# A change to a kernel

A Trainium2 kernel in raw Bass. Each change is traced through the code before it is run; then its result is given, and at the end why.

## The inputs

From the reference program:

~~~python
D_MODEL = 1024
BATCH = 1
SEQ = 512
DEPTH = 2
N_MIXERS = 2
D_FF = 4 * D_MODEL
NORM_EPS = 1e-6
GLA_HEADS = 4
GLA_DK = D_MODEL // 2 // GLA_HEADS
GLA_DV = D_MODEL // GLA_HEADS
GLA_GATE_RANK = 16
GLA_TAU = 16.0
GLA_CHUNK = 64
GLA_IN = 2 * GLA_HEADS * GLA_DK + 2 * D_MODEL + GLA_GATE_RANK
DIFF_HEADS = 8
DIFF_DH = D_MODEL // DIFF_HEADS // 2
DIFF_DV = 2 * DIFF_DH
DIFF_IN = 3 * D_MODEL
ROPE_THETA = 500000.0
ROPE_DIM = DIFF_DH // 4
Q_BLOCK = 128
N_GLA = (DEPTH + 1) // 2
N_DIFF = DEPTH // 2
DEPTH_2 = 1
CHUNK = 64
A_HEADS = 4
A_HEAD_DIM = 128
A_WIDTH = A_HEADS * A_HEAD_DIM
A_KV_RANK = 128
IDX_HEADS = 8
IDX_DIM = 64
TOPK_MAX = 256
B_HEADS = 4
B_KEY_DIM = 128
B_VAL_DIM = 128
B_WIDTH = B_HEADS * B_VAL_DIM
B_FORGET = B_HEADS * B_KEY_DIM
D_MIX = A_WIDTH + B_WIDTH
REL_BUCKETS = 32
REL_MAX_DIST = 256
DEEPNORM_ALPHA = (2.0 * DEPTH_2) ** 0.25
DEEPNORM_BETA = (8.0 * DEPTH_2) ** -0.25
LN_EPS = 1e-5
RMS_EPS = 1e-6
_drawn_inputs = setup_inputs
def setup_inputs(seed=0):
    out = dict(first_inputs(seed))
    for name, value in second_inputs(seed + 1).items():
        if name != "x":
            out[name + "_2"] = value
    return out
def setup_inputs(seed=0):
    import zlib
    import numpy as np
    out = dict(_drawn_inputs(seed))
    spreads = {}
    factors = {'gla_b_a': 4.622,
     'gla_b_r': 8.0,
     'gla_norm_g': 5.562,
     'diff_subln_g': 5.791,
     'w_uk_2': 3.377,
     'kv_norm_g_2': 8.0,
     'rel_bias_2': 8.0,
     'lb_logits_2': 5.344,
     'hgrn_norm_g_2': 5.994,
     'ln_b_2': 2.869}
    for name, (base, spread) in spreads.items():
        noise = np.random.default_rng([zlib.crc32(name.encode()), seed]).standard_normal(out[name].shape)
        drawn = base * np.exp(spread * noise) if base else spread * noise
        out[name] = __import__('jax').numpy.asarray(drawn.astype(out[name].dtype))
    for name, factor in factors.items():
        out[name] = (out[name] * factor).astype(out[name].dtype)
    return out
~~~

## The kernel

This version passes the check below. Parts that the changes do not touch are left out, as marked.

~~~python
import math
from contextlib import ExitStack
import numpy as np
import concourse.bass as bass
from concourse import mybir
F = mybir.dt.float32
R = mybir.dt.float32r
I32 = mybir.dt.int32
U32 = mybir.dt.uint32
ALU = mybir.AluOpType
ACT = mybir.ActivationFunctionType
AX = mybir.AxisListType
P = 128
T = 512
# ... lines 15 to 24 left out
C2 = float(np.float32(int((TWO_PI - C1) * 2 ** 22) / 2.0 ** 22))
C3 = TWO_PI - C1 - C2
VEC = {"n00": (0, 8), "n01": (8, 8), "n10": (16, 8), "n11": (24, 8), "fin": (32, 8),
       "ada_b": (40, 96), "b_a": (136, 4), "b_r": (140, 8), "gla_g": (148, 2), "sub_g": (150, 1),
# ... lines 29 to 36 stand in the diff
BLOCKS = 231
ORDER_2 = ([("iq", j) for j in range(4)] + [("ik", 0), ("c", 0)]
           + [(n, h) for h in range(2) for n in ("f", "q", "i")] + [("qa", 0), ("f", 2), ("q", 2), ("i", 2), ("qa", 1)]
           + [("f", 3), ("q", 3), ("i", 3), ("qa", 2), ("ga", 0), ("gb", 0), ("qa", 3), ("gb", 1), ("ga", 1)]
           + [("gb", 2), ("gb", 3), ("ga", 2), ("ga", 3)])
SLOT_2 = {k: n for n, k in enumerate(ORDER_2)}
TICK_FIRST = 26
KORDER_2 = (4, 5, 6, 7, 0, 1, 2, 3)
class Signals:
# ... lines 46 to 58 left out
    def done(self, name, *key):
        stage = self.STAGES.get(name.split("_")[0])
        of = f"{stage}_{self.engine}" if stage else name
        self.order += 1
        return self.count_up(of, name, key, 1, self.engine, self.order)
    def landed(self, name, *key):
        return self.count_up("dma_" + name, name, key, 16, "", 0)
# ... lines 66 to 70 left out
    def at(self, name, *key):
        return (name, key) + self.table.get((name, key), ("", 0, "", 0))
# ... lines 73 to 78 left out
    def wait_ge(self, *events):
        if not self.real:
            return
        for name, key, of, value, engine, order in events:
            assert value > 0, (name, key)
            if value <= self.value.get(of, 0) or engine and order <= self.order.get(engine, 0):
                continue
            self.op.wait_ge(self.sig.sem(of), value)
            self.value[of] = value
            if engine:
                self.order[engine] = order
class Ring:
    def __init__(self, sig, bufs, *first):
        self.sig, self.bufs, self.place, self.n, self.ends, self.first = sig, bufs, {}, 0, {}, first
    def begin(self):
        self.n, self.ends = 0, {}
    def take(self, key, *ends):
        i = self.n % len(self.bufs)
        self.n += 1
        self.place[key] = i
        before, self.ends[i] = self.ends.get(i, self.first), ends
        return self.bufs[i], [self.sig.at(*e) for e in before]
# ... lines 101 to 107 stand in the diff
def raw_of(b):
    return b if b < FIRST else b % 3
def slot_of(b):
# ... lines 111 to 113 left out
FOURTH = (MLP0 + 3, DIFF + 3, MLP1 + 3, TWO + 3)
BANKS.update({DIFF_WO + 2: 4, DIFF_WO + 3: 5})
BANK = [BANKS.get(b, "turns" if b in THIRD or b in FOURTH else b % 2) for b in range(TWO_WO)]
# ... lines 117 to 126 left out
HALF = (slice(0, T // 2), slice(T // 2, T))
# ... lines 128 to 172 left out
def build(nc, D, out):
    ctx = ExitStack()
    with ctx:
        sig = Signals(lambda n: ctx.enter_context(nc.semaphore(n)))
        at, done, landed = sig.at, sig.done, sig.landed
        def sb(name, shape, dt=F, c=ctx):
            return c.enter_context(nc.sbuf_tensor("sb_" + name, shape, dt))
# ... lines 180 to 185 left out
        CB = sb("CB", [P, 1024])
        with ExitStack() as place:
            Wl = sb("Wl", [P, 4, 8, 128], R, place)
        sb("three_of_Wl", [P, 3072])
        con = sb("con", [P, NCON])
        RAW = sb("RAW", [P, 3, 1024])
        vec = sb("vec", [P, NVEC])
        ones = sb("ones", [P, 128])
        MOD = sb("MOD", [P, 2, 48])
# ... lines 195 to 202 stand in the diff
        TMD = sb("TMD", [P, 2, T])
        hgs = sb("hgs", [P, 4])
        lst, lmv = sb("lst", [P, 4, 12]), sb("lmv", [P, 4, 4])
        PS = ctx.enter_context(nc.psum_tensor("PS", [P, 8, T], F))
        ada_ctx, gla_ctx, diff_ctx, third_ctx, later_ctx = (ExitStack() for _ in range(5))
        ARW = sb("ARW", [P, 3, 1024], c=ada_ctx)
        with gla_ctx:
            qd, ki, ksT, sct = (sb(n, [P, 2, T], c=gla_ctx) for n in ("qd", "ki", "ksT", "sct"))
            gvT, rg = sb("vT", [P, 2, 4, 256], c=gla_ctx), sb("rg", [P, 2, 2, T], c=gla_ctx)
# ... lines 212 to 219 stand in the diff
        with ExitStack() as place:
            sb("before_fourth", [P, 1536], c=place)
            W5h, W5l = (sb(n, [P, 8, 128], R, place) for n in ("W5h", "W5l"))
        with diff_ctx:
            dvT = sb("dvT", [P, 3, 4, 128], c=diff_ctx)
            RC, RSn = sb("ropec", [P, T], c=diff_ctx), sb("ropes", [P, T], c=diff_ctx)
            QK = sb("QK", [P, 2, 2, T], c=diff_ctx)
            WK = sb("WK", [P, 16, T], c=diff_ctx)
# ... lines 228 to 230 left out
            posi = sb("posi", [P, T], I32, c=diff_ctx)
        OV = lambda x, n: x[:, 2 * n:2 * n + 2, :].rearrange("p a (c m) -> p (a c) m", m=128)
        WH = [Wh[:, n] for n in range(3)] + [OV(Oh, n) for n in range(4)] + [W3h[:], W5h[:]]
        WL = [Wl[:, n] for n in range(3)] + [OV(Ol, n) for n in range(4)] + [W3l[:], W5l[:]]
        CPS = PS[:, 0:2, :].rearrange("p a t -> p (a t)")
        flat = lambda x: x.rearrange("p a t -> p (a t)")
        RAWS = [RAW[:, n, :] for n in range(3)] + [flat(x[:]) for x in (qd, ki, ksT, sct)]
        AW = [ARW[:, n, :] for n in range(3)] + [flat(x) for n in range(2) for x in (gvT[:, n], rg[:, n])]
# ... lines 239 to 244 stand in the diff
        cT, ctok = sb("cT", [P, T]), sb("ctok", [P, 4, 128])
        with later_ctx:
# ... lines 247 to 252 stand in the diff
        dec = sb("dec2", [P, 4, 8])
        lb2 = sb("lb2", [P, 7, 4])
        st = sb("st2", [P, 16, 4])
        wuk, wuv = sb("wuk", [P, 4, 128]), sb("wuv", [P, 4, 128])
        scr = nc.dram_tensor("scr", (4, 128, 640), F, kind="Internal").ap()
# ... lines 258 to 260 left out
        bank = lambda b: TB.buf(("turns", b)) if BANK[b] == "turns" else PS[:, BANK[b], :]
        ada_buf = lambda s: s % 11 if s < 16 else (s - 16) % 3
        ada_before = lambda s: s - 11 if s < 16 else 11 + s - 16 if s < 19 else s - 3
        half = lambda b, s: PS[:, 4, HALF[1]] if s and b in SPLIT else bank(b)[:, HALF[s]]
# ... lines 265 to 271 stand in the diff
        G456 = Ring(sig, [PS[:, i, :] for i in (4, 5, 6)])
        TA = Ring(sig, [TMA[:, i, :] for i in range(5)])
# ... lines 274 to 276 left out
        WA = Ring(sig, [WK[:, i, :] for i in range(13)])
# ... lines 278 to 281 left out
        SG = Ring(sig, [SSQ[:], RS[:], FB[:, 5, :]])
        PT = Ring(sig, [FB[:, i, :] for i in range(2, 5)] + [x[:, 3, :] for x in (SH, vT)])
        IX = Ring(sig, [x[:, h, :] for h in (2, 3) for x in (K, Q)])
        rings = (IX, SG, TB, G45, G456, TA, TD, TP, WA, WP, WD, FR, PB, PT)
# ... lines 286 to 291 stand in the diff
        lb, oml, noml = lb2[:, 4, :], lb2[:, 5, :], lb2[:, 6, :]
        SL = {1: (0, 256), 2: (256, 384), 3: (640, 512)}
# ... lines 294 to 296 left out
        TOK = [slice(i * 128, (i + 1) * 128) for i in range(4)]
        LNG, LNB = SEL[:, 0:1024], MKP[:, 0:1024]
        Y = [x[:, n:n + 2, :].rearrange("p a t -> p (a t)") for x in (Bc, SH) for n in (0, 2)]
        TBIAS = [SEL[:, 0:T], SEL[:, T:2 * T], FB[:, 0, :], FB[:, 1, :]]
        SCALE = 128.0 ** -0.5
        gates_of = {25: MOD[:, 0, 16:24], 121: MOD[:, 1, 16:24], 33: MOD[:, 0, 40:48], 129: MOD[:, 1, 40:48]}
        gate_mod = {25: (0, 16), 121: (1, 16), 33: (0, 40), 129: (1, 40)}
        tri = C("tri").unsqueeze(1).to_broadcast([P, 4, 128])
# ... lines 305 to 311 stand in the diff
        for g in range(4):
            PLAN += [(D["w1_0"][g * 8 + c], 128) for c in range(8)] + [(D["w2_0"][g * 8 + c], 128) for c in range(8)]
        for h in range(8):
            PLAN += [(D["diff_in"][j], 128) for j in (h, 8 + h, 16 + h)]
        PLAN += [(D["diff_wo"][j], 128) for j in range(8)]
        for g in range(4):
            PLAN += [(D["w1_1"][g * 8 + c], 128) for c in range(8)] + [(D["w2_1"][g * 8 + c], 128) for c in range(8)]
        where = {"iq": D["in_iq"], "c": D["in_c"], "qa": D["in_q"], "ga": D["in_ag"], "q": D["in_b"], "f": D["in_b"][4:8],
                 "i": D["in_b"][8:12], "gb": D["in_b"][12:16]}
        PLAN += [(D["in_ik"], 72) if n == "ik" else (where[n][j], 128) for n, j in ORDER_2]
        PLAN += [(D["wo_2"][slot_of(TWO_WO + j) if j < 3 else j], 128) for j in range(8)]
        def sync_program(e):
            def weights(b):
# ... lines 325 to 329 left out
                e.op.dma_start(RAWS[raw_of(b)][:, 0:8 * m], src).then_inc(*landed(f"raw{raw_of(b)}", b))
            def ada(s):
                if s >= 11:
                    e.wait_ge(at("mod", *ADA_TILES[ada_before(s)]))
                e.op.dma_start(AW[ada_buf(s)], D["ada"][ADA_TILES[s]]).then_inc(*landed(f"ada{ada_buf(s)}", s))
# ... lines 335 to 338 left out
            def bias_table(h):
                ap = scr[h]
                skew = bass.AP(tensor=ap.tensor, offset=ap.offset + 127, ap=[[639, 128], [1, 512]])
                e.op.dma_start(TBIAS[h], skew).then_inc(*landed(f"bias{h}", h))
            e.op.dma_start(CB[0:1, :], D["c"]).then_inc(*landed("c"))
            xT = D["xT"].rearrange("(c p) t -> p c t", p=P)
            for n in range(4):
                e.op.dma_start(X[:, 2 * n:2 * n + 2, :], xT[:, 2 * n:2 * n + 2, :]).then_inc(*landed(f"x{n}", n))
                if n == 1:
                    e.op.dma_start(vec[:], D["vec"]).then_inc(*landed("vec"))
            for j in range(8):
                ada(2 * j)
                ada(2 * j + 1)
                if j == 0:
                    weights(1)
# ... lines 354 to 360 stand in the diff
                weights(b)
            for b in range(FIRST, MLP0):
                slot(b)
            e.wait_ge(at("proj", MLP0 - 1), at("o_lo", GLA_WO, 7))
            e.op.dma_start(posi[:], D["pos"].to_broadcast([P, T])).then_inc(*landed("pos"))
            e.op.dma_start(lamb[:], D["lam"].to_broadcast([P, 256])).then_inc(*landed("lam"))
# ... lines 367 to 369 left out
            e.op.dma_start(hot, D["hot"]).then_inc(*landed("hot"))
# ... lines 371 to 373 left out
            e.op.dma_start(wuk[:], D["w_uk"].rearrange("p (h r) -> p h r", h=4)).then_inc(*landed("wuk"))
            e.op.dma_start(wuv[:], D["w_uv"].rearrange("p (h r) -> p h r", h=4)).then_inc(*landed("wuv"))
            for b in range(MLP1, TWO):
                if MLP1 + 8 <= b < MLP1 + 13:
                    h = b - MLP1 - 8
                    e.wait_ge(at("rel_copy", h))
                    if h < 4:
                        e.op.dma_start(scr[h][:, 0:512], TA.buf(("rel", h))).then_inc(*landed(f"scr{h}", h))
                    else:
                        e.op.dma_start(scr.rearrange("h p n -> p h n")[:, :, 512:640],
                                       four(TA.buf(("rel", h)))).then_inc(*landed(f"scr{h}", h))
                slot(b)
            for n in range(30):
                if n == 4:
                    e.wait_ge(at("ik_row"))
                    e.op.dma_start(ik[64:128, :], ik[0:64, :]).then_inc(*landed("ik"))
# ... lines 390 to 404 left out
            for n, to in enumerate((LNG, LNB)):
                ap = D["ln"]
                e.op.dma_start(to, bass.AP(tensor=ap.tensor, offset=ap.offset + n * 1024,
                                           ap=[[0, 128], [1, 1024]])).then_inc(*landed("ln", n))
            for b in range(TWO_WO + 2, BLOCKS):
                slot(b)
            for i in range(4):
                for f in range(2):
                    fs = slice(f * T, (f + 1) * T)
                    e.wait_ge(at("y", i, f))
                    e.op.dma_start(out[TOK[i], fs], Y[i][:, fs]).then_inc(*landed("out", i, f))
            e.wait_ge(at("out", 3, 1))
        def pe_program(e):
            mm = e.op.matmul
# ... lines 419 to 425 left out
            def add_k(b, k, rhs, first, last):
                hi, lo = rhs
# ... lines 428 to 431 left out
                ins = mm(to[0:m, :], WL[si][:, k, 0:m], hi[:, k, :], start=False, stop=last)
                if last:
                    ins.then_inc(*done("proj", b))
            def add_half(b, k, rhs, s):
                hi, lo = rhs
                si, to, ts = slot_of(b), half(b, s), HALF[s]
# ... lines 438 to 440 left out
                ins = mm(to, WL[si][:, k, :], hi[:, k, ts], start=False, stop=k == 7)
# ... lines 442 to 486 left out
            def turned(to, src, n=4):
                for i in range(n):
                    ins = e.op.transpose(to[:, i * 128:(i + 1) * 128], src[:, i * 128:(i + 1) * 128], ident)
# ... lines 490 to 500 left out
            def sum_over_rows(key, src, ready, banks=TB):
                to, free = banks.take(key, ("rows_ln", key))
                e.wait_ge(ready, *free)
                mm(to, ones[:], src, start=True, stop=True).then_inc(*done("rows", key))
# ... lines 505 to 510 left out
            for n in range(2):
                ins = mm(PS[:, n, :], ones[0:1, :], CB[0:1, n * T:(n + 1) * T], start=True, stop=True)
            ins.then_inc(*done("c_row"))
            busy(8)
            for j in range(8):
                e.wait_ge(at("sq", 0, j))
                mm(PS[:, 7, :], ones[:], TA.buf(("sq", 0, j)), start=j == 0, stop=j == 7).then_inc(*done("stat", 0, j))
            busy(16)
            for j in range(8):
# ... lines 520 to 526 left out
                    open_block(j + 2)
                    for k in range(j + 1):
                        add_k(j + 2, k, (Hh, Hl), k == 0, False)
# ... lines 530 to 537 stand in the diff
                e.wait_ge(at("evac_d", GLA + 6 * h + 2), at("evac_d", GLA + 6 * h + 3), *free)
                for t in range(4):
                    ts = slice(t * 128, (t + 1) * 128)
                    ins = mm(to[:, ts], ki[:, b, ts], qd[:, b, ts], start=True, stop=True)
                ins.then_inc(*done("g_sc", h))
            def gla_states(h, n0):
# ... lines 544 to 547 left out
                for par in range(2):
                    e.wait_ge(*free[par])
                    lo = 64 * par
                    for n in [n for n in ns if n % 2 == par]:
                        w = (n - n0) // 2 * 256
                        ins = mm(to[par][:, w:w + 256], four(ksT[:, b, :])[lo:lo + 64, n // 2, :],
                                 gvT[:, b][lo:lo + 64, n // 2, :], start=True, stop=True)
                    ins.then_inc(*done("g_kv", h, n0, par))
            def gla_out(h):
# ... lines 557 to 560 left out
                else:
                    e.wait_ge(at("evac_a", 5), at("g_min", 0))
                for v in range(2):
                    vs = slice(v * 128, (v + 1) * 128)
                    for t in range(4):
                        to = PS[:, 6 + v, t * 128:(t + 1) * 128]
                        mm(to, gvT[:, b, t, vs], sct[:, b, t * 128:(t + 1) * 128], start=True, stop=False)
                        for n in (2 * t, 2 * t + 1):
                            if n > 0:
                                u = 64 * (n % 2)
                                ins = mm(to[:, u:u + 64], GS[:, n - 1, vs], qd[:, b, n * 64:(n + 1) * 64],
                                         start=False, stop=n % 2 == 1)
                ins.then_inc(*done("g_o", h))
            def gla_tick(n):
                for kind, a, step in due(GLA_TASKS, n):
                    if kind == "v":
                        to, free = TB.take(("gv",) + a, ("g_v",) + a)
                        e.wait_ge(at("evac_a", GLA + 6 * a[0] + a[1]), at("con"), *free)
# ... lines 579 to 636 left out
            def diff_scores(h, *blocks):
                e.wait_ge(at("d_rope", h, 0), at("d_rope", h, 1))
                for i in blocks:
# ... lines 640 to 646 left out
                    for m in range(2):
                        r = slice(64 * m, 64 * m + 64)
                        ins = mm(SCORES(h, i)[:, m, :], QK[r, b, 0, i * 128:(i + 1) * 128], QK[r, b, 1, 0:L], start=True,
                                 stop=True)
                ins.then_inc(*done("d_sc", h, blocks[-1]))
            def diff_turn(h, *blocks):
# ... lines 653 to 655 left out
                for i in blocks:
                    e.wait_ge(at("d_p", h, i))
                    ins = turned(to[:, 384:] if i == 0 else to, WA.buf(("p1", h, i)), i + 1)
                ins.then_inc(*done("d_pt", h, blocks[0]))
            def diff_weigh(h, i):
# ... lines 661 to 664 left out
                for s in range(i + 1):
                    ins = mm(PS[:, 7, i * 128:(i + 1) * 128], dvT[:, h % 3, s, :], src[:, s * 128:(s + 1) * 128],
# ... lines 667 to 702 left out
            def diff_out(blocks, *ks):
                for k in ks:
                    e.wait_ge(at("o_lo", DIFF_WO, k))
# ... lines 706 to 741 left out
            open_block(DIFF_WO + 3)
# ... lines 743 to 745 left out
            for j in range(4, 7):
                project(DIFF_WO + j, (Oh, Ol))
            last_block(DIFF_WO + 7, 3)
            def rel_bias(b):
# ... lines 750 to 761 stand in the diff
                L = 128 * (i + 1)
                for e8 in heads:
                    r = slice(64 * (e8 % 2), 64 * (e8 % 2) + 64)
                    to, free = G456.take(("ix", i, e8), ("ix_relu", i, e8))
                    e.wait_ge(at("evac_a", TWO + 3), at("ik"), *free)
                    mm(to[:, 0:L], IQ[r, e8 // 2, i * 128:(i + 1) * 128], ik[r, 0:L], start=True,
                       stop=True).then_inc(*done("ix", i, e8))
            def index_step(step):
                if step == 1:
                    to, free = TB.take("iw", ("iwt",))
                    e.wait_ge(at("evac_a", TWO + 4), *free)
                    for i in range(4):
                        ins = e.op.transpose(to[:, i * 8:(i + 1) * 8], FB[64:72, 1, i * 128:(i + 1) * 128],
                                             ident[64:72, 64:72])
                    ins.then_inc(*done("iw"))
                index_scores((step + 1) // 2, range(0, 4) if step % 2 else range(4, 8))
            def level(h, lv):
# ... lines 779 to 785 left out
                for t in range(4):
                    ts = slice(t * 128, (t + 1) * 128)
                    ins = mm(to[:, ts], left[:, ts], right[:, ts], start=True, stop=True)
                ins.then_inc(*done("r_lev", h, lv))
            def rec_step(h, step):
# ... lines 791 to 804 left out
                elif step == 7:
                    to, free = zip(*(G456.take(("rst", h, par), ("r_copy", h, par)) for par in range(2)))
                    e.wait_ge(at("r_ks", h), at("i_v", h))
                    for par in range(2):
                        e.wait_ge(*free[par])
                        lo = 64 * par
                        for n in [n for n in range(7) if n % 2 == par]:
                            ins = mm(to[par][:, n // 2 * 128:(n // 2 + 1) * 128],
                                     four(TA.buf(("b2", h)))[lo:lo + 64, n // 2, :],
                                     four(vT[:, h, :])[lo:lo + 64, n // 2, :], start=True, stop=True)
                        ins.then_inc(*done("r_kv", h, par))
                elif step == 8:
# ... lines 817 to 819 left out
                    for t in range(4):
                        to = PS[:, 7, t * 128:(t + 1) * 128]
                        mm(to, four(vT[:, h, :])[:, t, :], SH[:, h, t * 128:(t + 1) * 128], start=True, stop=False)
                        for n in (2 * t, 2 * t + 1):
                            if n > 0:
# ... lines 825 to 829 left out
                                ins = mm(to[:, u:u + 64], S2[:, n - 1, :], Q[:, h, n * 64:(n + 1) * 64],
# ... lines 831 to 834 left out
            def att_logits(h, *blocks):
                for i in blocks:
                    L = 128 * (i + 1)
# ... lines 838 to 842 left out
                    ins = mm(to[:, 0:L], K[:, h, i * 128:(i + 1) * 128], cT[:, 0:L], start=True, stop=True)
# ... lines 844 to 849 left out
            def att_weigh(h, i):
# ... lines 851 to 855 left out
                for s in range(i + 1):
                    ins = mm(PS[:, 7, i * 128:(i + 1) * 128], ctok[:, s, :],
# ... lines 858 to 926 left out
            def rows_low(i, f, k, last):
                to, (_, wl) = rows_bank(i, f), rows_weights(f, k)
                e.wait_ge(*(at("w_lo", b) for b in range(TWO_WO + 4 * f, TWO_WO + 4 * f + 4)))
                ins = mm(four(to), Oh[:, k, TOK[i]], wl, start=False, stop=last, skip_group_check=True)
# ... lines 931 to 953 left out
        def act_program(e):
# ... lines 955 to 1098 left out
            def gla_tick(n):
                for kind, a, step in due(GLA_TASKS, n):
                    if kind == "v":
# ... lines 1102 to 1104 left out
                        act(gvT[:, h % 2, :, v * 128:(v + 1) * 128], four(TB.buf(("gv",) + a)),
                            ACT.Copy).then_inc(*done("g_v", *a))
                    elif kind == "ks":
                        e.wait_ge(at("g_kt", a))
                        core_free(a)
                        act(ksT[:, a % 2, :], TB.buf(("gk", a)), ACT.Copy).then_inc(*done("g_ks", a))
# ... lines 1111 to 1123 left out
            def gla_evac(b):
                h, j = divmod(b - GLA, 6)
                if j < 2:
                    copied(b, ("gv", h, j), ("g_vt", h, j))
                elif j > 3:
                    v = j - 4
# ... lines 1130 to 1137 stand in the diff
            gla_evac(6)
            gates_first(0)
            w_hi(FIRST + 1)
# ... lines 1141 to 1158 left out
            def hidden(first, g, c):
# ... lines 1160 to 1162 left out
                act(to, bank(b), ACT.Relu).then_inc(*done("evac_a", b))
                e.wait_ge(at("evac_a", b))
# ... lines 1165 to 1178 left out
            def rel_copies(step):
                h = step - 5
                if 0 <= h <= 4:
                    to, free = TA.take(("rel", h), (f"scr{h}", h))
                    e.wait_ge(at("rel_pe", h), *free)
                    act(to, TB.buf(("rel", h)), ACT.Copy).then_inc(*done("rel_copy", h))
# ... lines 1185 to 1215 left out
            def diff_copy(h, i):
                to, free = WA.take(("pT", h, i), ("d_o", h, i))
                L = 256 if i == 1 else T
                e.wait_ge(at("d_pt", h, i), *free)
                act(to[:, 0:L], TB.buf(("dp", h, i))[:, 0:L], ACT.Copy).then_inc(*done("d_pT", h, i))
            def diff_values(h):
# ... lines 1222 to 1224 left out
                act(dvT[:, h % 3], four(TB.buf(("dv", h))), ACT.Copy).then_inc(*done("d_v", h))
            def diff_square(h):
# ... lines 1227 to 1229 left out
                act(on, PS[:, 7, :], ACT.Copy).then_inc(*done("d_on", h))
# ... lines 1231 to 1256 left out
            for n in range(24):
                h, j = divmod(n, 3)
                if j < 2:
                    to, free = WA.take(("q", h, j), ("d_turn", h, j), ("d_q2", h, j))
                    e.wait_ge(at("proj", DIFF + n), *free)
                    act(to, bank(DIFF + n), ACT.Copy, scale=0.125 if j == 0 else 1.0).then_inc(*done("evac_a", DIFF + n))
# ... lines 1263 to 1278 left out
            diff_high(6)
            w_hi(DIFF_WO + 3)
            diff_copy(7, 1)
# ... lines 1282 to 1287 stand in the diff
            mlp(MLP1, 3, lambda c: rel_copies(c + 1))
            border(4)
            e.wait_ge(at("wuv"))
            act(wuv[:], wuv[:], ACT.Copy, scale=1.0 / ALPHA).then_inc(*done("wuv_s"))
            act(hgs[:], V("hg_g", 0, 4), ACT.Copy, scale=1.0 / ALPHA).then_inc(*done("hg_s"))
            def index_relu(i, heads):
                L = 128 * (i + 1)
# ... lines 1295 to 1305 left out
            def rec_step(h, step):
# ... lines 1307 to 1317 left out
                elif step == 6:
                    to, free = TA.take(("b2", h), ("r_kv", h, 1))
                    e.wait_ge(at("r_kt", h), *free)
                    act(to, TB.buf(("rk", h)), ACT.Copy).then_inc(*done("r_ks", h))
                elif step == 7:
                    for par in range(2):
# ... lines 1324 to 1329 left out
                        act(S2[:, par:par + 2 * m - 1:2, :],
                            G456.buf(("rst", h, par))[:, 0:m * 128].rearrange("p (n w) -> p n w", w=128),
                            ACT.Copy).then_inc(*done("r_copy", h, par))
                elif step == 8:
                    on, free = TA.take(("ron", h), ("r_ob", h))
                    e.wait_ge(at("r_o", h), *free)
                    act(on, PS[:, 7, :], ACT.Copy).then_inc(*done("r_on", h))
# ... lines 1337 to 1475 left out
        def dve_program(e):
            tt, ts, stt = e.op.tensor_tensor, e.op.tensor_scalar, e.op.scalar_tensor_tensor
# ... lines 1478 to 1485 left out
            def ada(s):
                layer, t = ADA_TILES[s]
                w, col = AW[ada_buf(s)], MOD[:, layer, t:t + 1]
# ... lines 1489 to 1522 left out
            def h_low(i, j, s):
                to, hi = Hl[:, j, HALF[s]], Hh[:, j, HALF[s]].bitcast(F)
# ... lines 1525 to 1552 left out
            def o_lo(stage, k, src, before=None):
# ... lines 1554 to 1602 left out
            def gla_states(h, n0):
                for n in range(n0, min(n0 + 4, 7)):
                    src = G45.buf(("gst", h, n0, n % 2))[:, (n - n0) // 2 * 256:((n - n0) // 2 + 1) * 256]
                    e.wait_ge(at("g_kv", h, n0, n % 2))
                    if n == 0:
                        if h:
                            e.wait_ge(at("g_o", h - 1))
                        e.op.tensor_copy(GS[:, 0, :], src).then_inc(*done("g_state", h, 0))
                    else:
                        e.wait_ge(at("g_state", h, n - 1), at("g_dec", h))
                        stt(GS[:, n, :], GS[:, n - 1, :], gdec[:, h, n:n + 1], src, ALU.mult,
                            ALU.add).then_inc(*done("g_state", h, n))
            def gla_norm(h):
# ... lines 1616 to 1619 left out
                for v in range(2):
                    stt(on[v], PS[:, 6 + v, :], V("gla_g", v), s1, ALU.mult, ALU.mult).then_inc(*done("g_x", h, v))
# ... lines 1622 to 1626 left out
            def gla_tick(n):
                for kind, a, step in sorted(due(GLA_TASKS, n), key=lambda task: (task[0], task[2]) != ("head", 2)):
# ... lines 1629 to 1636 left out
                    elif kind == "head" and step == 3 and a == 3:
                        s1 = TA.buf(("gs", 3, 0))
                        e.wait_ge(at("g_sq", 3, 1))
                        tt(s1, s1, TA.buf(("gs", 3, 1)), ALU.add).then_inc(*done("g_ss_last"))
# ... lines 1641 to 1644 left out
                    elif kind == "r":
                        h, v = a
                        b = GLA + 6 * h + 4 + v
                        e.wait_ge(at("s_inv", b), at("evac_a", b))
# ... lines 1649 to 1652 left out
            def gla_evac(b):
                h, j = divmod(b - GLA, 6)
                if j == 2:
                    kst, free = TD.take(("kst", h), ("g_kt", h))
                    e.wait_ge(at("proj", b), at("g_ek", h), *free)
                    tt(kst, bank(b), EX[:, h % 2, 2, :], ALU.mult).then_inc(*done("g_kst", h))
                    core_free(h)
                    tt(ki[:, h % 2, :], bank(b), EX[:, h % 2, 1, :], ALU.mult).then_inc(*done("evac_d", b))
                elif j == 3:
                    e.wait_ge(at("proj", b), at("g_eb", h))
                    core_free(h)
                    stt(qd[:, h % 2, :], bank(b), 128.0 ** -0.5, EX[:, h % 2, 0, :], ALU.mult,
# ... lines 1665 to 1670 stand in the diff
            gates_then(0)
            w_lo(FIRST + 2)
            for b in (3, 4, 6, 5):
# ... lines 1674 to 1691 left out
            def hidden(first, g, c):
                b, r = first + 16 * g + c, TA.buf(("relu", first + 16 * g + c))
                q, free = TD.take(("q", b), ("o_lo", first + 16 * g, c))
                e.wait_ge(at("evac_a", b), *free)
# ... lines 1696 to 1700 left out
            def angles(step):
                ang, nn = WK[:, 0, :], WK[:, 1, :]
                if step == 1:
# ... lines 1704 to 1706 left out
                    ts(ang, ang, C("freq"), None, ALU.mult).then_inc(*done("ang_mid", 1))
                    e.wait_ge(at("ang_mid", 1))
                    ts(nn, ang, 1.0 / TWO_PI, 12582912.0, ALU.mult, ALU.add).then_inc(*done("ang_mid", 2))
                    e.wait_ge(at("ang_mid", 2))
                    ts(nn, nn, -12582912.0, None, ALU.add).then_inc(*done("ang_mid", 3))
                elif step == 2:
                    for n, c in enumerate((C1, C2, C3)):
                        e.wait_ge(at("ang_mid", 3 + n))
                        stt(ang, nn, -c, ang, ALU.mult, ALU.add).then_inc(*done("ang_mid", 4 + n))
                elif step == 3:
                    e.wait_ge(at("ang_mid", 6))
                    ts(ang, ang, 3.1415925, -3.1415925, ALU.min, ALU.max).then_inc(*done("ang"))
                    e.wait_ge(at("ang"))
                    stt(nn, ang, -1.0, ang, ALU.mult, ALU.max).then_inc(*done("ang_mid", 7))
                    e.wait_ge(at("ang_mid", 7))
                    ts(nn, nn, -1.0, math.pi / 2, ALU.mult, ALU.add).then_inc(*done("ang2"))
                elif step == 4:
# ... lines 1724 to 1727 left out
                    e.op.reduce_sum(lam2[:, 0:2], l4[:, :, 0, :], axis=AX.X).then_inc(*done("lam_sum"))
# ... lines 1729 to 1786 left out
            def diff_rope(h, j):
# ... lines 1788 to 1795 left out
                tt(QK[:, h % 2, j, :], WP.buf(("q2", h, j)), q3, ALU.add).then_inc(*done("d_rope", h, j))
            def diff_scaled(h):
                on = WA.buf(("on", h))
                e.wait_ge(at("d_rs", h), at("subg"))
                stt(on, on, subg, WA.buf(("sq", h)), ALU.mult, ALU.mult).then_inc(*done("d_y", h))
# ... lines 1801 to 1850 left out
            diff_low(6)
            w_lo(DIFF_WO + 3)
# ... lines 1853 to 1859 stand in the diff
            mlp(MLP1, 3, lambda c: lower_bounds(c + 1))
            border(4, MLP1)
            def index_add(i, heads):
                L = 128 * (i + 1)
                for e8 in heads:
                    b1 = IX.buf(("ix", i, e8))
                    e.wait_ge(at("ix_relu", i, e8), at("iwt"))
                    if e8 == 0:
                        ts(sel[i], b1[:, 0:L], iwt[:, i, 0:1], 0.0, ALU.mult, ALU.add).then_inc(*done("ix_add", i, 0))
                    else:
                        e.wait_ge(at("ix_add", i, e8 - 1))
                        stt(sel[i], b1[:, 0:L], iwt[:, i, e8:e8 + 1], sel[i], ALU.mult,
                            ALU.add).then_inc(*done("ix_add", i, e8))
                    if e8 == 7:
                        e.wait_ge(at("ix_add", i, 7))
                        tt(sel[i][:, L - 128:L], sel[i][:, L - 128:L], C("adm"), ALU.add).then_inc(*done("top", i, -1))
            def top(i, r):
# ... lines 1877 to 1880 left out
                if r == 15:
                    e.wait_ge(at("top", i, r))
                    ts(MK[i], sel[i], -3.3e38, -1.0, ALU.is_le, ALU.add).then_inc(*done("mask_1", i))
                    e.wait_ge(at("mask_1", i))
                    ts(MK[i], MK[i], NEG, None, ALU.mult).then_inc(*done("mask", i))
# ... lines 1886 to 1922 left out
            def att_logits(h, *blocks):
                for i in blocks:
                    L = 128 * (i + 1)
# ... lines 1926 to 2037 left out
        def pool_program(e):
# ... lines 2039 to 2060 left out
            def from_middle(h, *lvs):
                for lv in lvs:
                    half = LEVELS[lv]
                    full = lambda x: x.rearrange("p (n c) -> p n c", c=2 * half)
# ... lines 2065 to 2067 left out
                    tt(full(f), full(Bc[:, h, :]), ref, ALU.subtract).then_inc(*done("r_f", h, lv))
# ... lines 2069 to 2074 left out
            def rec_step(h, step):
# ... lines 2076 to 2083 left out
                elif step == 4:
# ... lines 2085 to 2088 left out
                    tt(chunks(b1), b3, b3[:, :, 63:64].to_broadcast([P, 8, 64]), ALU.subtract).then_inc(*done("r_tl", h))
# ... lines 2090 to 2093 left out
                elif step == 7:
                    d, free = TP.take(("ds", h), ("r_state", h, 6))
                    e.wait_ge(at("r_copy", h, 1), at("r_dec", h), *free)
                    for n in range(1, 7):
# ... lines 2098 to 2102 left out
                        tt(S2[:, n, :], d[:, 0:128], S2[:, n, :], ALU.add).then_inc(*done("r_state", h, n))
# ... lines 2104 to 2116 left out
def shape_constants():
    con = np.zeros((P, NCON), np.float32)
    def put(name, a):
        o, n = CON[name]
        con[:, o:o + n] = a
    s, t = np.arange(P)[:, None], np.arange(P)[None, :]
    put("ident", (s == t))
    put("tri", (s // 64 == t // 64) & (s <= t))
    put("scan", np.broadcast_to((np.arange(T) % 64 != 0).astype(np.float32), (P, T)))
    lev = [(s // (2 * h) == t // (2 * h)) & (s // h % 2 == 0) & (t // h % 2 == 1) for h in LEVELS] + [s == t]
    put("lev", np.concatenate(lev, axis=1))
    put("adm", np.where(t // 64 <= s // 64, 0.0, FILL))
# ... lines 2129 to 2134 stand in the diff
    nf = np.maximum(n, 1).astype(np.float32)
    large = 8 + (np.log(nf / np.float32(8)) / np.float32(math.log(32.0)) * np.float32(8)).astype(np.int32)
    buck = np.where(rel > 0, 16, 0) + np.where(n < 8, n, np.minimum(large, 15))
    hot = (np.arange(32)[:, None] == buck[None, :]).astype(np.float32)
    return con, hot
def tiles(w, cols=128):
    w = np.ascontiguousarray(w)
    n = w.shape[1] // cols
    return np.ascontiguousarray(w.reshape(8, P, n, cols).transpose(2, 1, 0, 3)).reshape(n, P, 8 * cols)
def layout(i):
    col = lambda v: np.ascontiguousarray(v).reshape(-1, P).T
    a = {k: np.asarray(v) for k, v in i.items()}
    con, hot = shape_constants()
# ... lines 2148 to 2162 stand in the diff
        d[f"w2_{l}"] = np.concatenate([tiles(a["mlp_w2"][l][r * 1024:(r + 1) * 1024]) for r in range(4)])
    d["diff_in"] = tiles(a["diff_w_in"][0])
    d["diff_wo"] = tiles(a["diff_w_o"][0])
    d["lam"] = np.ascontiguousarray(a["diff_lambda"][0].reshape(1, 256))
    w = a["w_in_2"][0]
    d["in_q"] = tiles(w[:, 0:512])
    d["in_c"] = tiles(w[:, 512:640])
    d["in_iq"] = tiles(w[:, 640:1152])
    d["in_ik"] = tiles(w[:, 1152:1224], 72)[0]
    d["in_ag"] = tiles(w[:, 1224:1736])
# ... lines 2173 to 2179 stand in the diff
def kernel(**inputs):
    import concourse.bacc as bacc
    from concourse.bass_utils import run_bass_kernel_spmd
    nc = bacc.Bacc("TRN2", target_bir_lowering=False, num_devices=1, dynamic_dma_scratch_size=2048)
    arrays = layout(inputs)
    D = {k: nc.dram_tensor(k, v.shape, mybir.dt.from_np(v.dtype), kind="ExternalInput").ap() for k, v in arrays.items()}
    out = nc.dram_tensor("y", (T, 1024), F, kind="ExternalOutput").ap()
    build(nc, D, out)
    r = run_bass_kernel_spmd(nc, [arrays], core_ids=[0])
    return np.ascontiguousarray(r.results[0]["y"]).reshape(1, T, 1024)
~~~

## The check

Each version is built for the chip and then run in the instruction-level simulator with its race detector on. The run must end, and the outputs must be finite and agree with the reference within bounds. A version can fail by a data race, a semaphore race, a deadlock, NaN or inf, wrong values, a read of memory that it has not written, or a refusal by the build. The simulator fills memory that was never written with NaN and refuses most reads of bytes that still belong to an earlier tile.

## Change 1, to the kernel above

~~~diff
--- before.py
+++ after.py
@@ -29,8 +29,8 @@
        "kv_g": (151, 1), "hg_g": (152, 4), "lb": (156, 8)}
 NVEC = 164
 CON = {"scan": (0, 512), "lev": (512, 7 * 128), "ident": (1408, 128), "tri": (1536, 128),
-       "adm": (1664, 128), "cau": (1792, 128), "freq": (1920, 1)}
-NCON = 1921
+       "adm": (1664, 128), "cau": (1792, 128), "freq": (1920, 1), "stack": (1921, 6)}
+NCON = 1927
 ROT = [n ^ 8 if n < 16 else n for n in range(32)]
 LEVELS = (32, 16, 8, 4, 2, 1)
 GLA, GLA_WO, MLP0, DIFF, DIFF_WO, MLP1, TWO, TWO_WO = 1, 25, 33, 97, 121, 129, 193, 223
@@ -101,7 +101,7 @@
     def buf(self, key):
         return self.bufs[self.place.get(key, 0)]
 def block_size(b):
-    return 16 if b == 0 else 72 if b == TWO + 4 else 128
+    return 48 if b == 0 else 72 if b == TWO + 4 else 128
 FIRST = 7
 BANKS = {0: 0, 1: 2, 2: 3, 3: 4, 4: 5, 5: 6, 6: 1}
 THIRD = {MLP0 + 2: 7, DIFF + 2: 7, DIFF_WO + 3: 8, MLP1 + 2: 9, TWO + 2: 9}
@@ -195,8 +195,8 @@
         SC = sb("SC", [P, 4, 8])
         nbr = sb("nbr", [P, 8])
         epsb = sb("epsb", [P, 2])
-        relb = sb("relb", [32, 4])
-        rb = sb("rb", [32, 4, 128])
+        relb = sb("relb", [64, 4])
+        rb = sb("rb", [64, 4, 128], R)
         SSQ = sb("SSQ", [P, T])
         RS = sb("RS", [P, T])
         TMA = sb("TMA", [P, 5, T])
@@ -212,8 +212,7 @@
             GS = sb("S", [P, 7, 256], c=gla_ctx)
             EX = sb("EX", [P, 2, 3, T], c=gla_ctx)
             gdec = sb("dec", [P, 4, 8], c=gla_ctx)
-            al = sb("al", [16, T], c=gla_ctx)
-            wa2 = sb("wa2", [16, T], c=gla_ctx)
+            als, wa2s = (sb(n, [48, T], R, gla_ctx) for n in ("als", "wa2s"))
         with third_ctx:
             sb("before_third", [P, 26 * 256], c=third_ctx)
             W3h, W3l = (sb(n, [P, 8, 128], R, third_ctx) for n in ("W3h", "W3l"))
@@ -239,6 +238,7 @@
         exf = EX[:].rearrange("p a b t -> p (a b t)")
         AW += [exf[:, 1024 * n:1024 * n + 1024] for n in range(3)] + [GS[:].rearrange("p n v -> p (n v)")[:, 0:1024]]
         ada_ctx.close()
+        al, wa2 = SSQ[0:48, :], GS[0:48, 4:6, :].rearrange("p n v -> p (n v)")
         SEL = sb("SEL", [P, 1152])
         MKP = sb("MK", [P, 1280])
         MK = [MKP[:, 64 * i * (i + 1):64 * (i + 1) * (i + 2)] for i in range(4)]
@@ -247,6 +247,9 @@
             WH, WL = (w + [sb(n, [P, 8, 128], R, later_ctx)[:]] for w, n in ((WH, "W4h"), (WL, "W4l")))
         WH += [Wh[:, 3]] + [OV(Hh, n) for n in range(4)]
         WL += [Wl[:, 3]] + [OV(Hl, n) for n in range(4)]
+        with ExitStack() as place:
+            sb("before_hots", [P, 2048], c=place)
+            hots = sb("hots", [64, 640], R, place)
         K, Q, Bc, SH, vT = (sb(n, [P, 4, T]) for n in ("K2", "Q2", "B2", "SH", "vT2"))
         FB = sb("FB", [P, 6, T])
         iwt, m8 = sb("iwt", [P, 4, 8]), sb("m8", [P, 3, 8])
@@ -265,7 +268,7 @@
         Z = lambda h: PS[:, 7, :] if h == 0 else TB.buf(("z", h))
         SCORES = lambda h, i: PS[:, 5:7, 0:256] if (h, i) == (7, 1) else {
             3: PS[:, 4:6, :], 2: PS[:, 5:7, 0:384], 1: PS[:, 4:7:2, 0:256], 0: PS[:, 5:7, 384:512]}[i]
-        hot = CB[0:32, 0:640]
+        hot = CB[0:64, 0:640]
         S2 = CB[:, 0:896].rearrange("p (n v) -> p n v", v=128)
         TB = Ring(sig, [PS[:, i, :] for i in (2, 3)], ("evac_a", 1), ("evac_a", 2))
         G45 = Ring(sig, [PS[:, i, :] for i in (4, 5)], ("evac_d", 3), ("evac_d", 4))
@@ -286,6 +289,8 @@
         V = lambda n, j=0, k=1: vec[:, VEC[n][0] + j:VEC[n][0] + j + k]
         C = lambda n: con[:, CON[n][0]:CON[n][0] + CON[n][1]]
         ident = C("ident")
+        whole = lambda n, p: C("stack")[0:p, 2 * n:2 * n + 1]
+        high = lambda n, p: C("stack")[0:p, 2 * n + 1:2 * n + 2]
         four = lambda x: x.rearrange("p (a b) -> p a b", a=4)
         chunks = lambda x: x.rearrange("p (n c) -> p n c", c=64)
         nlam, subg = lam2[:, 5:6], lam2[:, 6:7]
@@ -305,7 +310,7 @@
         AB = [(SC[:, 0, :], MOD[:, 0, 0:8], 0, 0), (SC[:, 1, :], MOD[:, 0, 24:32], 0, 1),
               (SC[:, 2, :], MOD[:, 1, 0:8], 1, 0), (SC[:, 3, :], MOD[:, 1, 24:32], 1, 1)]
         H_FREE = [None, GLA + 23, MLP0 + 55, DIFF + 23, MLP1 + 55]
-        PLAN = [(D["w_a"], 16)]
+        PLAN = [(D["w_a"], 48)]
         for h in range(4):
             PLAN += [(D["gla_in"][j], 128) for j in (8 + 2 * h, 9 + 2 * h, 4 + h, h, 16 + 2 * h, 17 + 2 * h)]
         PLAN += [(D["gla_wo"][j], 128) for j in range(8)]
@@ -354,7 +359,7 @@
                     weights(0)
                 if j < 5:
                     weights(j + 2)
-            e.op.dma_start(wa2[:], D["w_a2"]).then_inc(*landed("wa2"))
+            e.op.dma_start(wa2, D["w_a2"]).then_inc(*landed("wa2"))
             e.op.dma_start(con[:], D["con"]).then_inc(*landed("con"))
             e.op.dma_start(relb[:], D["rel"]).then_inc(*landed("rel"))
             for b in range(FIRST, FIRST + 3):
@@ -530,8 +535,8 @@
                 busy({0: 10, 1: 4}.get(j, 0))
             def gla_gates(h):
                 to, free = TB.take(("z", h), ("g_min", h)) if h else (Z(0), [at("rstd", 0)])
-                e.wait_ge(at("wa2"), at("evac_a", 0), *free)
-                mm(to, wa2[:, h * 128:(h + 1) * 128], al[:], start=True, stop=True).then_inc(*done("z", h))
+                e.wait_ge(at("wa2_st"), at("al_st"), *free)
+                mm(to, wa2s[:, h * 128:(h + 1) * 128], als[:], start=True, stop=True).then_inc(*done("z", h))
             def gla_scores(h):
                 b = h % 2
                 to, free = TB.take(("gsc", h), ("g_sct", h))
@@ -750,12 +755,12 @@
                 h = b - MLP1 - 3
                 if 0 <= h <= 4:
                     to, free = TB.take(("rel", h), ("rel_copy", h))
-                    e.wait_ge(at("rel_rep"), at("hot"), *free)
+                    e.wait_ge(at("rel_rep"), at("hot_hi"), *free)
                     if h < 4:
-                        ins = mm(to, rb[:, h, :], hot[:, 0:512], start=True, stop=True)
+                        ins = mm(to, rb[:, h, :], hots[:, 0:512], start=True, stop=True)
                     else:
                         for n in range(4):
-                            ins = mm(to[:, n * 128:(n + 1) * 128], rb[:, n, :], hot[:, 512:640], start=True, stop=True)
+                            ins = mm(to[:, n * 128:(n + 1) * 128], rb[:, n, :], hots[:, 512:640], start=True, stop=True)
                     ins.then_inc(*done("rel_pe", h))
             mlp(MLP1, 3, rel_bias)
             def index_scores(i, heads):
@@ -1130,8 +1135,11 @@
                     silu_exp(b, ("r", h, v), ("g_r", h, v), nbr[:, 2 * h + v:2 * h + v + 1])
                     core_free(h)
                     act(rg[:, h % 2, v, :], bank(b), ACT.Identity, bias=V("b_r", 2 * h + v)).then_inc(*done("evac_a", b))
+            e.wait_ge(at("wa2"))
+            act(wa2s[:], wa2, ACT.Copy).then_inc(*done("wa2_hi"))
             e.wait_ge(at("proj", 0))
-            act(al[:], bank(0)[0:16, :], ACT.Copy).then_inc(*done("evac_a", 0))
+            act(als[:], bank(0)[0:48, :], ACT.Copy).then_inc(*done("al_hi"))
+            act(al, bank(0)[0:48, :], ACT.Copy).then_inc(*done("evac_a", 0))
             gla_evac(1)
             w_hi(FIRST)
             gla_evac(2)
@@ -1282,6 +1290,8 @@
             diff_square(7)
             diff_rstd(7)
             diff_high(7)
+            e.wait_ge(at("hot"), at("o_lo", DIFF_WO, 7))
+            act(hots[:], hot, ACT.Copy).then_inc(*done("hot_hi"))
             for j in range(7):
                 w_next(DIFF_WO + j)
                 square(3, j)
@@ -1665,6 +1675,15 @@
                         ALU.mult).then_inc(*done("evac_d", b))
                 elif j > 3:
                     one_more(b, ("r", h, j - 4))
+            def stacked(n, full, hi, *signal):
+                p = full.shape[0]
+                ts(full, full, whole(n, p), None, ALU.mult).then_inc(*done(signal[0] + "_own"))
+                e.wait_ge(at(signal[0] + "_own"), at(signal[0] + "_hi"))
+                stt(hi, hi.bitcast(F), high(n, p), full, ALU.mult, ALU.add).then_inc(*done(signal[0] + "_st"))
+            e.wait_ge(at("con"), at("wa2_hi"))
+            stacked(1, wa2, wa2s[:], "wa2")
+            e.wait_ge(at("evac_a", 0))
+            stacked(0, al, als[:], "al")
             w_lo(FIRST)
             gates_first(0)
             w_lo(FIRST + 1)
@@ -1853,7 +1872,12 @@
             diff_scaled(7)
             diff_low(7)
             e.wait_ge(at("rel"))
-            e.op.tensor_copy(rb[:], relb[:].unsqueeze(2).to_broadcast([32, 4, 128])).then_inc(*done("rel_rep"))
+            e.op.tensor_copy(rb[:], relb[:].unsqueeze(2).to_broadcast([64, 4, 128])).then_inc(*done("rel_hi"))
+            e.wait_ge(at("rel_hi"))
+            ts(relb[:], relb[:], whole(2, 64), None, ALU.mult).then_inc(*done("rel_own"))
+            e.wait_ge(at("rel_own"))
+            stt(rb[:], rb[:].bitcast(F), high(2, 64), relb[:].unsqueeze(2).to_broadcast([64, 4, 128]), ALU.mult,
+                ALU.add).then_inc(*done("rel_rep"))
             for j in range(7):
                 residual(DIFF_WO, DIFF_WO + j, j)
                 slot(DIFF_WO + j)
@@ -2129,6 +2153,12 @@
     put("cau", np.where(t <= s, 0.0, NEG))
     inv = (np.float32(500000.0) ** (-np.arange(0, 16, 2, dtype=np.float32) / np.float32(16))).astype(np.float32)
     p = np.arange(P) % 64
+    for n, (a, b) in enumerate(((16, 32), (32, 48), (32, 64))):
+        con[0:b, CON["stack"][0] + 2 * n + 1] = 1.0
+        con[a:b, CON["stack"][0] + 2 * n] = 1.0
+        con[a:b, CON["stack"][0] + 2 * n + 1] = -1.0
+    con[32:48, CON["stack"][0]] = 0.0
+    con[32:48, CON["stack"][0] + 1] = 1.0
     put("freq", np.where(p < 16, np.where(p < 8, -inv[p % 8], inv[p % 8]), 0.0).astype(np.float32)[:, None])
     rel = np.arange(640) - 511
     n = np.abs(rel)
@@ -2148,15 +2178,15 @@
     parts = [a["norm_g"][0, 0], a["norm_g"][0, 1], a["norm_g"][1, 0], a["norm_g"][1, 1], a["final_g"],
              a["ada_b"], a["gla_b_a"], a["gla_b_r"], a["gla_norm_g"], a["diff_subln_g"], a["kv_norm_g_2"],
              a["hgrn_norm_g_2"], a["lb_logits_2"]]
-    d = {"con": con, "hot": hot, "vec": np.ascontiguousarray(np.concatenate([col(v) for v in parts], axis=1))}
+    d = {"con": con, "hot": np.ascontiguousarray(np.tile(hot, (2, 1))), "vec": np.ascontiguousarray(np.concatenate([col(v) for v in parts], axis=1))}
     d["xT"] = np.ascontiguousarray(a["x"][0].T)
     d["pos"] = np.ascontiguousarray(a["positions"])
     d["ada"] = np.ascontiguousarray(a["ada_w"].transpose(0, 2, 1)).reshape(2, 48, P, 1024)
     d["c"] = np.ascontiguousarray(a["c"])
     g = a["gla_w_in"][0]
     d["gla_in"] = tiles(g[:, :3072])
-    d["w_a"] = tiles(g[:, 3072:], 16)[0]
-    d["w_a2"] = np.ascontiguousarray(a["gla_w_a2"][0])
+    d["w_a"] = tiles(np.tile(g[:, 3072:], (1, 3)), 48)[0]
+    d["w_a2"] = np.ascontiguousarray(np.tile(a["gla_w_a2"][0], (3, 1)))
     d["gla_wo"] = tiles(a["gla_w_o"][0])
     for l in range(2):
         d[f"w1_{l}"] = tiles(a["mlp_w1"][l])
@@ -2173,7 +2203,7 @@
     d["in_b"] = tiles(w[:, 1736:3784])
     d["w_uk"] = np.ascontiguousarray(a["w_uk_2"][0].transpose(1, 0, 2)).reshape(P, 512)
     d["w_uv"] = np.ascontiguousarray(a["w_uv_2"][0].transpose(1, 0, 2)).reshape(P, 512)
-    d["rel"] = np.ascontiguousarray(a["rel_bias_2"])
+    d["rel"] = np.ascontiguousarray(np.tile(a["rel_bias_2"], (2, 1)))
     d["wo_2"] = tiles(a["w_o_2"][0])
     d["ln"] = np.concatenate([a["ln_g_2"], a["ln_b_2"]])
     return d
~~~

### Trace

1. Hunks in order.
- CON/NCON: `"stack": (1921, 6)`, NCON 1927.
- `block_size(0)` goes from 16 to 48.
- `relb` becomes [64,4]; `rb` becomes [64,4,128] in R.
- `al`/`wa2` [16,T] in `gla_ctx` become `als`/`wa2s` [48,T] R.
- `al` is now `SSQ[0:48]`; `wa2` is now `GS[0:48, 4:6]`.
- `hots` [64,640] R is a placed alias behind `before_hots`.
- `hot` is 64 rows of CB.
- `whole`/`high` column views are added.
- PLAN[0] width is 48, and the wa2 DMA target changes.
- `gla_gates` waits `wa2_st`, `al_st`; `rel_bias` waits `hot_hi` and reads `hots`.
- ScalarE: copies to `wa2s`, `als`, `al`, and later `hots`.
- VectorE: `stacked`, and a hi/lo split of `rb`.
- Host: `stack` constants and tiled arrays.

2. Arithmetic of `stacked`: each result is `hi*high + full*whole`. For n=0 (al), rows 0-15 have high 1, whole 0, giving hi. Rows 16-31 have -1 and 1, giving full - hi = lo. Rows 32-47 are reset to whole 0, high 1, giving hi. For n=1 (wa2), rows 0-31 are hi and 32-47 are lo. The K=48 product sums hi·hi + lo·hi + hi·lo. For n=2, rows 0-31 of `rb` are hi and 32-63 lo, against `hot` tiled twice. The values are right.

3. Are the matmul operands legal? `wa2s[:, h*128:(h+1)*128]` is 48 rows by 128 columns and `als` is 48 by 512. Both are R and both start at partition 0. `rb` and `hots` both have 64 rows. The output is at most 512 fp32 columns, one bank. Nothing is wrong here.

4. Is `wa2` inside a live ada buffer? `GS[:, 4:6]` flattened is elements 1024 to 1535. The last AW buffer is `[:, 0:1024]` of GS, so they are disjoint. ScalarE reads it after `at("wa2")`. `stacked` scales it in place only after `at("wa2_hi")`, which the line `e.wait_ge(at("con"), at("wa2_hi"))` provides. VectorE later writes state rows 4 and 5 in program order, behind `g_kv`. This closes.

5. `al` over SSQ: `act(al, ...)` signals `evac_a` 0, and VectorE waits on it before `stacked(0, ...)`. `al_hi` is waited inside, before the `stt`. Any use of SSQ by the earlier norm would be in left-out lines. Projection 0 itself uses Hh/Hl from that norm. Nothing printed opposes this.

6. `rb`: the `tensor_copy` signals `rel_hi`, the scale of `relb` waits for it, and the `stt` waits `rel_own`. PE waits `rel_rep`. Ordered.

7. `hots` takes its address from the allocation stack. Question: what else lives in those bytes while it is written? Count floats per partition from base A, where ARW starts.
- ARW is 3072, so while it is open `gla_ctx`, `third_ctx`, the fourth place and `diff_ctx` each start at A+3072.
- Fourth place: `before_fourth` 1536 ends at 4608. W5h is 4608-5632 and W5l is 5632-6656.
- Diff: dvT 3072-4608, RC 4608-5120, RSn 5120-5632, QK 5632-7680.
- After `ada_ctx.close()`: SEL 1152 and MKP 1280 reach 2432, then cT 512 and ctok 512 reach 3456. W4h is 3456-4480 and W4l is 4480-5504.
- `before_hots` 2048 from 3456 reaches 5504, so `hots` is 5504-6144.

So `hots` clears W4, yet lies over the last 128 floats of W5h, which is `W5h[:, 7, :]`. It also covers the first 512 floats of W5l, which is `W5l[:, 0:4, :]`, and some of RSn and QK[:,0].

8. Who uses W5? `WH`/`WL` entry 8 is W5h/W5l: three Wh slots, four OV slots, W3 as 7, W5 as 8. `THIRD` has `DIFF_WO + 3: 8`. ScalarE fills it with `w_hi(DIFF_WO + 3)` after `diff_high(6)`, and VectorE with `w_lo(DIFF_WO + 3)`. PE consumes it between `open_block(DIFF_WO + 3)` and the loop `for j in range(4, 7): project(DIFF_WO + j, (Oh, Ol))`. The three lines in between are left out, but block 124 is a full K=1024 projection of Oh/Ol and so includes k=7.

9. When does ScalarE write `hots`? The line is `e.wait_ge(at("hot"), at("o_lo", DIFF_WO, 7))`, then `act(hots[:], hot, ACT.Copy)`. `hot` is a DMA that sync issues before the MLP1 slots, with its guards partly left out. `o_lo` 7 is a VectorE event saying that Ol[:,7] has been written. It covers the end of head 7's QK, RSn and `on` uses. It says nothing about PE's use of W5.

10. Can PE have finished with W5 by then? The k=7 product with the low part reads Ol[:,7], and that exists only once `o_lo` (DIFF_WO, 7) has fired. `diff_out` shows the wait, `e.wait_ge(at("o_lo", DIFF_WO, k))`. Its stationary operand for block 124 is `W5h[:, 7, :]`, exactly the 128 floats under `hots[:, 0:128]` on partitions 0-63. So PE's read and ScalarE's write are both released by the same event, and neither waits for the other. The only event that would order them is `proj` of DIFF_WO+3, which is not in the printed wait. The later `w_next(DIFF_WO + j)` calls stand after the copy in ScalarE's program.

11. Does anything earlier on ScalarE imply it? The preceding calls are `diff_square(7)`, `diff_rstd(7)` and `diff_high(7)`. All feed Oh/Ol[:,7], so they come before the k=7 matmuls and cannot depend on their completion. The Trainium skill's overview says that engines run in parallel and synchronize only through semaphores, so program order on ScalarE gives nothing against PE.

12. Which way would it fall? PE also has k=7 of the earlier output blocks, so its read of W5h k=7 would likely come after the overwrite and give wrong numbers too. The detector needs only the unordered pair.

13. The reader side of `hots`: `rel_bias` waits `hot_hi`, and Q, which lies over the same bytes, is written in stage TWO, later. No fault was found there.

14. Weighing: the split arithmetic, GS alias and `rb` chain hold. The fault is the placement of `hots` over W5h/W5l, with a wait on `o_lo` 7 alone. On every schedule the k=7 read of W5h has no order against the ScalarE copy. Wrong values would be a consequence, but the race should be reported first. The remaining doubt is the omitted lines around block DIFF_WO+3. The forecast is a data race between ScalarE's write of `hots` and PE's read of W5.

Verdict before the run: it fails with a data race (chance of passing: 10 in 100).

### Result

The version failed with a data race.

~~~text
RaceCondition: Single-core race (core 0)
WRITE(sb_hots) without proper synchronization with prior op READ(sb_W5l) which is PE instruction #3678, but this WRITE is only synchronized with PE instructions through #3675.
Prior Instruction I-4834 :  PE Matmult wait:S[w_lo]>=125 out=[dt.float32@PS_set+2560:[[4096, 128], [1, 512]]] in=[dt.float32r@sb_Oh_set:[[4096, 128], [1, 512]], dt.float32r@sb_W5l_set:[[1024, 128], [1, 128]]] start_tensor_calc=False stop_tensor_calc=False tile_size=(128, 128) tile_position=(0, 0) 
Current Instruction I-9558 : ACT Activation wait:S[o_lo]>=48 out=[dt.float32r@sb_hots_set:[[640, 64], [1, 640]]] in=[dt.float32@sb_CB_set:[[1024, 64], [1, 640]], 0, 1, 0] func=ActivationFunctionType.Copy  update:S[hot_hi]++1
~~~

## Trying a fix

Step 10 found it. The write of `sb_hots`, I-9558, waits for `S[o_lo]>=48` and is ordered only through PE #3675. The read of `sb_W5l`, I-4834, is PE #3678 and waits for `S[w_lo]>=125`. The copy needs `proj` of `DIFF_WO + 3`.

~~~diff
--- before.py
+++ after.py
@@ -1291,9 +1291,9 @@
             diff_rstd(7)
             diff_high(7)
-            e.wait_ge(at("hot"), at("o_lo", DIFF_WO, 7))
-            act(hots[:], hot, ACT.Copy).then_inc(*done("hot_hi"))
             for j in range(7):
                 w_next(DIFF_WO + j)
                 square(3, j)
+            e.wait_ge(at("hot"), at("o_lo", DIFF_WO, 7), at("proj", DIFF_WO + 3))
+            act(hots[:], hot, ACT.Copy).then_inc(*done("hot_hi"))
             mlp(MLP1, 3, lambda c: rel_copies(c + 1))
             border(4)
~~~

The wait for `proj` of `DIFF_WO + 3` orders the copy behind the last matmul that reads W5h or W5l. Placed after the loop, it cannot hold back `w_next` or `square`, so a deadlock is unlikely, and `hot_hi` still precedes the MLP1 calls that `rel_bias` serves. No space or DMA count changes. The remaining risk is a later fault that the first one hid, such as Q written over `hots`, or wrong values. Chance of passing: 84 in 100.

The patched version passed the check.

The pass confirms the fault and the patch, a cure: the copy now waits for PE's last read of `W5h` and `W5l`. The patched version was not run on a chip. The run does not separate the wait from the move behind the seven `square(3, j)` calls, and only the wait supplies the missing order in printed lines. The bodies of `w_next` and `square` are left out, so whether their waits would also have ordered the moved copy cannot be read here. No other printed place shows the slip.

## Why change 1 failed

The rule, from the overview of the Trainium skill, is that engines run in parallel and only semaphores order them. Before the change `rel_bias` read `hot` in CB directly, so nothing wrote these bytes at this point and the slot needed no such guard. A chip could be harmed: the k = 7 products need the same `o_lo` event that releases the overwrite. No run shows wrong values.

The trace in hindsight. Steps 7 to 10 decided it: addresses, the `W5` user, then a wait that says nothing of PE's reads. The layout recounts correctly.

The message names `W5l` read with `Oh`; step 10 developed only the `W5h[:, 7, :]` pair. Both overlaps stand in step 7, so the cause is the same.

Step 10 is false in "The only event that would order them is `proj` of DIFF_WO+3": `wait_ge` treats a later signal of the same engine as covering earlier ones, so a `proj` of `DIFF_WO + 4` would order them too.

Step 5 rested on left-out lines about SSQ, and step 8 on the three left out after `open_block(DIFF_WO + 3)`. The message settles that `W5l` is read. The pass of the patched version supports the `al`, `wa2` and `rb` chains, and the reader side of `hots`, within the simulator.

To carry over. When a new buffer is placed over old ones by a filler size, add up the floats per partition of every buffer under it, and require its first write to be ordered after the last use of those bytes on each engine. That use's own event, a later event of the same engine that covers it, or a chain of waits from one of these will do. An event that merely feeds the reader will not.
